# A change to a kernel

A Trainium2 kernel in raw Bass. Each change is traced through the code before it is run; then its result is given, and at the end why.

## The inputs

From the reference program:

~~~python
D_MODEL = 1024
BATCH = 1
SEQ = 256
DEPTH = 2
DEC_BATCH = 1
DEC_SEQ = 64
PAST_LEN = 256
CHUNK = 64
D_PLE = 256
N_ATT = (DEPTH + 1) // 2
N_REC = DEPTH // 2
HEAD_DIM = 64
FOX_HEADS = 8
Q_BLOCK = 128
SWA_HEADS = 8
SWA_KV_HEADS = 2
SWA_GROUP = SWA_HEADS // SWA_KV_HEADS
WINDOW = 128
WINDOW_CHUNKS = WINDOW // CHUNK
ML_HEADS = 4
ML_QK = 128
ML_V = 256
D_FF = 4096
CONV_W = 3
EPS = 1e-6
NEG = -1e30
ATT_SIZES = (FOX_HEADS * HEAD_DIM, FOX_HEADS * HEAD_DIM, FOX_HEADS * HEAD_DIM, FOX_HEADS, SWA_HEADS * HEAD_DIM, SWA_KV_HEADS * HEAD_DIM, SWA_KV_HEADS * HEAD_DIM)
REC_SIZES = (ML_HEADS * ML_QK, ML_HEADS * ML_QK, ML_HEADS * ML_V, ML_HEADS, ML_HEADS, ML_HEADS * ML_V)
ATT_IN = 3 * FOX_HEADS * HEAD_DIM + FOX_HEADS + SWA_HEADS * HEAD_DIM + 2 * SWA_KV_HEADS * HEAD_DIM
REC_IN = 2 * ML_HEADS * ML_QK + 2 * ML_HEADS * ML_V + 2 * ML_HEADS
ATT_OUT = (FOX_HEADS + SWA_HEADS) * HEAD_DIM
REC_OUT = ML_HEADS * ML_V
~~~

The reference program's inputs, by name, type and shape:

~~~text
x_prompt: float32 [1, 256, 1024]
x_sample: float32 [1, 64, 1024]
p_prompt: float32 [2, 1, 256, 256]
p_sample: float32 [2, 1, 64, 256]
cache_fox_k: float32 [1, 1, 256, 8, 64]
cache_fox_v: float32 [1, 1, 256, 8, 64]
cache_fox_logf: float32 [1, 1, 256, 8]
cache_swa_k: float32 [1, 1, 128, 2, 64]
cache_swa_v: float32 [1, 1, 128, 2, 64]
state_mlstm_c: float32 [1, 1, 4, 128, 256]
state_mlstm_n: float32 [1, 1, 4, 128]
state_mlstm_m: float32 [1, 1, 4]
state_ffn_conv: float32 [2, 1, 2, 4096]
ln_mix_pre: float32 [2, 1024]
ln_mix_post: float32 [2, 1024]
ln_ffn_pre: float32 [2, 1024]
ln_ffn_post: float32 [2, 1024]
w_att_in: float32 [1, 1024, 2312]
fox_fb: float32 [1, 8]
swa_sink: float32 [1, 8]
w_att_out: float32 [1, 1024, 1024]
w_rec_in: float32 [1, 1024, 3080]
rec_ig_b: float32 [1, 4]
rec_fg_b: float32 [1, 4]
rec_norm: float32 [1, 1024]
w_rec_out: float32 [1, 1024, 1024]
w_ffn_up: float32 [2, 1024, 8192]
ffn_conv_w: float32 [2, 3, 4096]
ffn_conv_b: float32 [2, 4096]
w_ffn_down: float32 [2, 4096, 1024]
w_ple: float32 [2, 256, 1024]
w_ple_gate: float32 [2, 1024, 1024]
~~~

## The kernel

This version passes the check below. Parts that the changes do not touch are left out, as marked.

~~~python
from contextlib import ExitStack
import concourse.bass as bass
from concourse import mybir
ACT = mybir.ActivationFunctionType
ALU = mybir.AluOpType
F32 = mybir.dt.float32
F32R = mybir.dt.float32r
X = mybir.AxisListType.X
P = 128
D = 1024
KT = D // P
TP, TS = 256, 64
T = TP + TS
# ... lines 14 to 16 left out
PAST = 256
HD = 64
NH = 8
MH, DK, DV = 4, 128, 256
EPS = 1e-6
NEG = -1e30
R = 4
TOK = [(0, 128), (128, 128), (256, 64)]
ATT_COLS = [P * j for j in range(12)] + [1544 + P * j for j in range(6)]
REC_COLS = [P * j for j in range(8)] + [2056 + P * j for j in range(8)] + [1024 + P * j for j in range(8)]
UNITS, at = {}, 0
for l, n_in in ((0, len(ATT_COLS)), (1, len(REC_COLS))):
    for name, n in ((f"in{l}", n_in), (f"out{l}", 8), (f"up{l}", 2 * FT), (f"down{l}", FT), (f"ple{l}", 2), (f"gate{l}", 8)):
        UNITS[name] = at
        at += n
N_UNITS = at
AHEAD = 3
# ... lines 34 to 55 left out
def recurrent_events():
# ... lines 57 to 61 left out
    for h in range(MH):
        halves = [("half", 18 + 2 * h + n // 2, n % 2) for n in range(4)] if h < MH - 1 else []
        out += [("vtok", h, t) for t in range(3)]
        for piece in (("chunk", h, 0), ("half",), ("chunk", h, 1), ("intra", h, 0), ("chunk", h, 2), ("half",), ("chunk", h, 3),
                      ("intra", h, 1), ("chunk", h, 4), ("intra", h, 2), ("half",), ("half",), ("heads", h)):
            if piece == ("half",):
                out += [halves.pop(0)] if halves else []
# ... lines 69 to 78 stand in the diff
        elif e[0] == "values" and e[1] % 6 == 0:
# ... lines 80 to 101 left out
NORMS = {f"{stage}{l}": 4 * l + i for l in range(2) for i, stage in enumerate(("mixpre", "mixpost", "ffnpre", "ffnpost"))}
def eights(stage, j):
    return 8 * (NORMS[stage] // 2) + j + 1
def encoder_step(nc, I, O):
    ctx = ExitStack()
    with ctx:
# ... lines 108 to 110 left out
        def sem(name):
            if name not in made:
                made[name] = ctx.enter_context(nc.semaphore(name))
            return made[name]
# ... lines 115 to 120 left out
        scr0 = base + 8 * T * 4
        scr1 = base + FT * T * 4 + 24 * T * 4
        OH, OL = FH[:, 0:8, :], FL[:, 24:32, :]
        cursor = [scr0]
        def scratch(name, shape, dt=F32):
            n = 4
            for s in shape[1:]:
                n *= s
            a = cursor[0]
            cursor[0] += (n + 31) // 32 * 32
            assert cursor[0] <= scr1, (name, cursor[0] - scr1)
            return nc_at(name, shape, dt, offset=a)
        xtok = scratch("xtok", [P, 3, D])
        petok = scratch("petok", [P, 2, 3, 256])
        prow = scratch("prow", [P, 2, P])
        nrow = scratch("nrow", [P, 2, P])
        pef = scratch("pef", [P, 4, T])
        wnr = scratch("wnr", [P, 2, KT, 8])
# ... lines 139 to 151 stand in the diff
        kdup = scratch("kdup", [P, 2, T])
# ... lines 153 to 156 left out
        kcs = scratch("kcs", [P, P])
# ... lines 158 to 160 left out
        FrowR = scratch("FrowR", [104, TP + PAST + TS], F32R)
# ... lines 162 to 168 left out
        cursor[0] = scr0
# ... lines 170 to 191 left out
        mix = sb("mix", [P, KT, T])
        sqb = sb("sqb", [P, KT, T])
# ... lines 194 to 201 left out
        diag = cv[:].rearrange("p s t -> p (s t)")[:, 0:3 * P].rearrange("p (t c) -> p t c", t=3)
        rstd = sb("rstd", [P, T])
        rstd2 = sb("rstd2", [P, T])
        PC = sb("PC", [P, 2, P])
        NC = sb("NC", [P, 2, P])
        cs = sb("cs", [P, 4, FT])
        csT = sb("csT", [P, P])
        peH = sb("peH", [P, 4, T], F32R)
        peL = sb("peL", [P, 4, T], F32R)
        wnH = sb("wnH", [P, 2, KT, 8], F32R)
        wnL = sb("wnL", [P, 2, KT, 8], F32R)
        ident = sb("ident", [P, P])
        ones = sb("ones", [P, P])
# ... lines 215 to 220 left out
        rcol = sb("rcol", [P, 3])
        bcol = sb("bcol", [8, 4])
        sgb = us
        bank = [ctx.enter_context(nc.psum_tensor(f"bank{i}", [P, 512], F32)) for i in range(8)]
        raw_landed = [sem(f"raw_landed{i}") for i in range(R)]
        hi_ready, lo_ready, unit_used = sem("hi_ready"), sem("lo_ready"), sem("unit_used")
        bank_done = [sem(f"bank_done{i}") for i in range(4)]
        def gid(name, i=0):
            return GROUPS[name, i]
        def gbank(g):
            return bank[g % 4]
        READ = {}
# ... lines 233 to 239 stand in the diff
            read_by(name, signal, n)
        for i in range(6):
            READ[gid("y", i)] = ("ytok", i + 1)
# ... lines 243 to 250 stand in the diff
        for l in range(2):
# ... lines 252 to 263 left out
        for gi in range(len(GROUPS)):
# ... lines 265 to 267 left out
        def bank_free(eng, g):
            if g >= 4:
                name, value = READ[g - 4]
                eng.wait_ge(sem(name), value)
        def bank_full(eng, g, it=0):
            signal, value = FULL[g]
            eng.wait_ge(signal, value + it)
# ... lines 275 to 288 left out
                eng.wait_ge(sem("sq"), 8 * NORMS[stage] + j + 1)
# ... lines 290 to 348 left out
        def _(pool):
# ... lines 350 to 363 left out
            par, ld_pe, ld_cache = sem("ld_par1"), sem("ld_pe"), sem("ld_cache")
# ... lines 365 to 367 left out
            for i, nm in enumerate(("ln_mix_pre", "ln_mix_post", "ln_ffn_pre", "ln_ffn_post")):
                pool.dma_start(nrow[64 + 8 * i:72 + 8 * i, 1, :], I[nm][1].rearrange("(j c) -> j c", c=P)).then_inc(par, 16)
            pool.dma_start(nrow[96:104, 1, :], I["rec_norm"][0].rearrange("(j c) -> j c", c=P)).then_inc(par, 16)
            for l in range(2):
                pool.dma_start(petok[:, l, 0:2, :], I["p_prompt"][l, 0].rearrange("(t p) d -> p t d", p=P)).then_inc(ld_pe, 16)
                pool.dma_start(petok[0:TS, l, 2, :], I["p_sample"][l, 0]).then_inc(ld_pe, 16)
            pool.dma_start(kcache[:], I["cache_fox_k"][0, 0].rearrange("(t p) h d -> p t (h d)", p=P)).then_inc(ld_cache, 16)
            pool.dma_start(vcache[:], I["cache_fox_v"][0, 0].rearrange("(t p) h d -> p t (h d)", p=P)).then_inc(ld_cache, 16)
            pool.dma_start(kcs[:], I["cache_swa_k"][0, 0].rearrange("p h d -> p (h d)")).then_inc(ld_cache, 16)
            pool.dma_start(vcs[:], I["cache_swa_v"][0, 0].rearrange("p h d -> p (h d)")).then_inc(ld_cache, 16)
            pool.dma_start(clf[:], I["cache_fox_logf"][0, 0].rearrange("(t p) h -> p t h", p=P)).then_inc(ld_cache, 16)
            pool.dma_start(sinkb[:], I["swa_sink"][0:1, :].to_broadcast([P, NH])).then_inc(ld_cache, 16)
            pool.dma_start(bcol[:, 0:1], I["fox_fb"].rearrange("a h -> h a"), allow_slow_non_contiguous=True).then_inc(ld_cache, 16)
            pool.dma_start(bcol[0:4, 1:2], I["rec_ig_b"].rearrange("a h -> h a"), allow_slow_non_contiguous=True).then_inc(ld_cache, 16)
            pool.dma_start(bcol[4:8, 1:2], I["rec_fg_b"].rearrange("a h -> h a"), allow_slow_non_contiguous=True).then_inc(ld_cache, 16)
            link(g.memset(Ut[:], 1.0))
            link(g.affine_select(out=Ut[:], in_=Ut[:], compare_op=ALU.is_ge, fill=0.0, base=0, pattern=[[1, P]], channel_multiplier=-1))
            link(g.tensor_copy(Ub[:], Ut[:]))
            link(g.memset(Ub[0:64, 64:128], 0.0))
# ... lines 387 to 398 left out
            n_st = [0]
# ... lines 400 to 402 left out
            def inverse_rms(stage):
                pool.wait_ge(sem("ms"), NORMS[stage] + 1)
# ... lines 405 to 411 stand in the diff
                    pool.wait_ge(sem("post_odd"), k)
                    g.tensor_tensor(xT[:, j, :], xT[:, j, :], mix[:, j, :], ALU.add).then_inc(sem("x_odd"), 1)
            inverse_rms("mixpre0")
            for l in range(2):
                if l == 0:
                    pool.wait_ge(ld_cache, 16 * 9)
                    store(O["s_swa_k"][0, 0, 0:64].rearrange("p h d -> p (h d)"), kcs[64:128, :])
                    store(O["s_swa_v"][0, 0, 0:64].rearrange("p h d -> p (h d)"), vcs[64:128, :])
                    pool.wait_ge(sem("lf_tok"), 1)
                    store(O["p_fox_logf"][0, 0].rearrange("(t p) h -> p t h", p=P), lftok[:, 0:2, :])
                    store(O["s_fox_logf"][0, 0], lftok[0:TS, 2, :])
# ... lines 423 to 433 left out
                else:
# ... lines 435 to 449 left out
                    store(O["p_ml_m"][0], mprev[0:1, 5, :])
# ... lines 451 to 460 stand in the diff
                        pool.wait_ge(sem(f"us{l}"), it * 2 + (s + 1))
                        g.tensor_tensor(fb[:, s, 0:TP], cv[:, s, 0:TP], us[:, s, 0:TP], ALU.mult)
                        g.tensor_tensor(fb[:, s, TP:T], cv[:, s, TP + 2:T + 2], us[:, s, TP:T], ALU.mult)
                        tail = gp[:, s, 192:324].rearrange("p (b r) -> p b r", b=2)[:, :, 64:66]
                        dst = cs[:, :, bass.ds(it * 2 + s, 1)].rearrange("p (b r) j -> p b (r j)", b=2)
# ... lines 466 to 473 left out
        def _(pe):
# ... lines 475 to 498 left out
            def stats(stage):
                for j in (0, KT - 1):
                    if j:
                        pe.wait_ge(sem("sq"), 8 * NORMS[stage] + KT)
                    else:
                        pe.wait_ge(sem("sq_added"), (KT - 2) * (NORMS[stage] + 1))
                    for t, c in enumerate((0, P, T - P)):
                        m = mmul(bank[4][:, t:t + 1], sqb[:, j, c:c + P], ones[:, 0:1], start=j == 0 and t == 0, stop=j > 0,
# ... lines 507 to 516 stand in the diff
                for t, (t0, n) in enumerate(TOK):
                    m = trans(gbank(gi)[:, t0:t0 + n], src(t, n)[:, col * P:(col + 1) * P], ident[0:n, 0:n])
# ... lines 519 to 536 stand in the diff
                pe.wait_ge(sem("narrow_split"), 1)
                out = gbank(gi)[0:8, 0:T]
                for k in range(KT):
                    mmul(out, wnH[:, l, k, :], hH[:, k, :], start=k == 0, stop=False)
                    mmul(out, wnH[:, l, k, :], hL[:, k, :], start=False, stop=False)
                    m = mmul(out, wnL[:, l, k, :], hH[:, k, :], start=False, stop=k == KT - 1)
                m.then_inc(bank_done[gi % 4], 1)
# ... lines 544 to 548 left out
            def input_attention():
                ahead([UNITS["in0"] + i for i in range(AHEAD)], [gid("in0", i) for i in range(AHEAD)], hH, hL,
# ... lines 551 to 577 stand in the diff
# ... lines 578 to 588 left out
            def turn_forget():
                pe.wait_ge(sem("lf_ready"), 1)
                for t, (t0, n) in enumerate(TOK):
                    m = trans(bank[5][0:n, t * 8:t * 8 + 8], lfz[:, 0, t0:t0 + n], ident[0:8, 0:8])
                m.then_inc(sem("lf_tr"), 1)
# ... lines 594 to 616 left out
                pe.wait_ge(sem("in_read0"), 12 if kind < 2 else 18)
# ... lines 618 to 626 left out
                    pe.wait_ge(sem("in_read0"), 18)
# ... lines 628 to 777 left out
            for l in range(2):
# ... lines 779 to 782 left out
                for i in range(8):
                    gi = gid(f"out{l}", i)
                    bank_free(pe, gi)
                    unit(UNITS[f"out{l}"] + i, gbank(gi)[:, 0:T], OH, OL,
                         hook=(lambda k: pe.wait_ge(sem(f"o_lo{l}"), k + 1)) if i == 0 else None)
                stats(f"mixpost{l}")
                spread_rms(f"mixpost{l}")
                u0, g0 = UNITS[f"up{l}"], gid(f"up{l}", 0)
                ahead(range(u0, u0 + AHEAD), range(g0, g0 + AHEAD), hH, hL,
                      lambda k: pe.wait_ge(sem("h_lo"), eights(f"ffnpre{l}", k)))
                stats(f"ffnpre{l}")
                bank_free(pe, g0 + 3)
# ... lines 795 to 801 left out
                for i in range(8):
# ... lines 803 to 807 left out
                    if i == 0:
                        gi = gid(f"cs{l}", 0)
                        bank_free(pe, gi)
                        trans(gbank(gi)[:, 0:P], cs[:].rearrange("p a j -> p (a j)"), ident[:]).then_inc(bank_done[gi % 4], 1)
                stats(f"ffnpost{l}")
                for i in range(8):
                    if i == 3:
                        spread_rms(f"ffnpost{l}")
                    gi = gid(f"ple{l}", i)
                    bank_free(pe, gi)
                    u = UNITS[f"ple{l}"] + i // 4
# ... lines 819 to 847 left out
        def _(act):
# ... lines 849 to 856 stand in the diff
            act.dma_start(wnr[:, 1], I["w_rec_in"][0][:, 2048:2056].rearrange("(k p) c -> p k c", p=P)).then_inc(sem("ld_narrow"), 16)
            def hi(u, it=None):
                if it is None:
                    if u >= N_UNITS:
                        return
                    act.wait_ge(raw_landed[u % R], 16 * (u // R + 1))
                    if u >= R:
                        act.wait_ge(unit_used, u - R + 1)
                else:
                    act.wait_ge(raw_landed[u % R], it * 16 + 16 * (u // R + 1))
                    act.wait_ge(unit_used, it * 4 + (u - R + 1))
                A(wh[:, u % R, :], raw[:, u % R, :], ACT.Copy).then_inc(hi_ready, 1)
# ... lines 869 to 874 stand in the diff
                n = TOK[t][1]
                bank_full(act, gi)
                dst = (Vtok, Ktok, Stok)[kind]
# ... lines 878 to 898 left out
            def o_hi(j):
                gi = gid("o", j)
                bank_full(act, gi)
                A(OH[:, j, :], gbank(gi)[:, 0:T], ACT.Copy).then_inc(sem("o_hi0"), 1)
            def input_attention():
# ... lines 904 to 931 stand in the diff
# ... lines 932 to 943 left out
            def input_recurrent():
# ... lines 945 to 948 left out
                for e in recurrent_events():
# ... lines 950 to 1009 left out
                    elif name == "heads":
                        for v in range(2):
# ... lines 1012 to 1018 stand in the diff
# ... lines 1019 to 1021 left out
# ... lines 1022 to 1030 stand in the diff
                act.wait_ge(sem(f"scratch_out{l}"), 1)
                u0 = UNITS[f"up{l}"]
# ... lines 1033 to 1045 left out
                u0 = UNITS[f"down{l}"]
                for i in range(8):
                    for q in range(4):
# ... lines 1049 to 1056 stand in the diff
                    bank_full(act, gi)
                    A(sqb[:, i, :], gbank(gi)[:, 0:T], ACT.Copy).then_inc(sem(f"ple_sb{l}"), 1)
# ... lines 1059 to 1066 stand in the diff
                x_hi(0)
# ... lines 1068 to 1091 left out
        def _(dve):
            V = nc.vector
            def lo(u, it=None):
                if it is None:
                    if u >= N_UNITS:
                        return
                    dve.wait_ge(hi_ready, u + 1)
                else:
                    dve.wait_ge(hi_ready, it * 4 + (u + 1))
                V.tensor_tensor(wl[:, u % R, :], raw[:, u % R, :], wh[:, u % R, :].bitcast(F32), ALU.subtract).then_inc(lo_ready, 1)
            def prenorm_lo(stage, l, j, col):
                dve.wait_ge(sem("h_hi"), eights(stage, j))
                V.scalar_tensor_tensor(out=hL[:, j, :], in0=xT[:, j, :], scalar=NC[:, l, col + j:col + j + 1],
                                       in1=hH[:, j, :].bitcast(F32), op0=ALU.mult, op1=ALU.subtract).then_inc(sem("h_lo"), 1)
            def mean_square(stage):
                dve.wait_ge(sem("sq_sum"), NORMS[stage] + 1)
                V.tensor_scalar(ms[:], bank[4][:, 0:3], 1.0 / D, EPS, ALU.mult, ALU.add).then_inc(sem("ms"), 1)
# ... lines 1109 to 1127 stand in the diff
                        low(j - 2)
# ... lines 1129 to 1132 left out
            def scaled(l, i, dst, rows=slice(0, P), factor=None, src_rows=None, last=True, name=None):
# ... lines 1134 to 1137 left out
                else:
                    ins = V.scalar_tensor_tensor(out=dst, in0=src, scalar=factor, in1=rstd[sr, :], op0=ALU.mult, op1=ALU.mult)
# ... lines 1140 to 1142 left out
            def narrow(l, z):
                bank_full(dve, gid(f"narrow{l}", 0))
                s = sem(f"narrow_step{l}")
                scaled(l, 0, z[:, 0, :], rows=slice(0, 8), last=False, name=f"narrow{l}").then_inc(s, 1)
                dve.wait_ge(s, 1)
                V.tensor_scalar(z[:, 0, :], z[:, 0, :], bcol[:, l:l + 1], None, ALU.add).then_inc(s, 1)
                dve.wait_ge(s, 2)
                k = 1 if l == 0 else 2
                V.scalar_tensor_tensor(out=z[:, k, :], in0=z[:, 0, :], scalar=-1.0, in1=z[:, 0, :], op0=ALU.mult, op1=ALU.max)\
                    .then_inc(sem("lf_abs" if l == 0 else "mlf_abs"), 1)
                V.tensor_scalar(z[:, 2 if l == 0 else 1, :], z[:, 0, :], 0.0, None, ALU.min).then_inc(s, 1)
            def in0_read(i):
                bank_full(dve, gid("in0", i))
                if i < 4:
                    scaled(0, i, mix[:, i, :], factor=HD ** -0.5)
                elif i < 8:
                    scaled(0, i, kT[:, i - 4, :])
                elif i < 12:
                    scaled(0, i, sqb[:, i - 8, :])
                elif i < 16:
                    scaled(0, i, mix[:, i - 8, :], factor=HD ** -0.5)
                elif i == 16:
                    for half in range(2):
                        for g in range(2):
                            scaled(0, i, kdup[64 * half:64 * half + 64, g, :], src_rows=slice(64 * g, 64 * g + 64), last=False)
                    scaled(0, i, kplain[:])
                else:
                    scaled(0, i, sqb[:, 4, :])
# ... lines 1171 to 1193 left out
            def o_lo(j):
# ... lines 1195 to 1213 stand in the diff
                                wnH[:].rearrange("p a b c -> p (a b c)").bitcast(F32), ALU.subtract).then_inc(sem("narrow_split"), 1)
                mean_square("mixpre0")
# ... lines 1216 to 1271 stand in the diff
                        if e[1]:
# ... lines 1273 to 1282 left out
            def input_recurrent():
# ... lines 1284 to 1329 left out
                    link(V.tensor_tensor(fl["t0"], fl["bt"], fl["mu"], ALU.add))
# ... lines 1331 to 1349 left out
                for e in recurrent_events():
                    name, a = e[0], e[1:]
# ... lines 1352 to 1358 stand in the diff
                        if i:
# ... lines 1360 to 1443 left out
            for l in range(2):
# ... lines 1445 to 1450 left out
                dve.wait_ge(sem(f"mix_{l}"), 8)
# ... lines 1452 to 1458 stand in the diff
                    for s in range(2):
# ... lines 1460 to 1462 left out
                        V.tensor_copy(gp[:, s, 258:260], hist)
# ... lines 1464 to 1470 stand in the diff
                                                   in1=cv[:, s, :], op0=ALU.mult, op1=ALU.add).then_inc(sem(f"conv{l}"), 1)
# ... lines 1472 to 1475 left out
                        lo(u0 + 2 * s + 1 + R, it)
# ... lines 1477 to 1484 stand in the diff
                dve.wait_ge(sem(f"mixf_{l}"), 8)
# ... lines 1486 to 1519 left out
    arrays, ins = {}, {}
# ... lines 1521 to 1523 left out
        ins[name] = nc.dram_tensor(f"in_{name}", a.shape, F32, kind="ExternalInput").ap()
# ... lines 1525 to 1528 left out
~~~

## The check

Each version is built for the chip and then run in the instruction-level simulator with its race detector on. The run must end, and the outputs must be finite and agree with the reference within bounds. A version can fail by a data race, a semaphore race, a deadlock, NaN or inf, wrong values, a read of memory that it has not written, or a refusal by the build. The simulator fills memory that was never written with NaN and refuses most reads of bytes that still belong to an earlier tile. The race detector takes semaphore waits and drains, with what follows from them, as order. Queue order serves between TensorE's matmuls and transposes, except in the row-tile case below; on another engine it does not order a compute instruction's write after an earlier compute instruction's read, whatever the distance. It also counts as data races, when nothing orders them, two engines on one PSUM bank and 32-partition quadrant, reads included; two matmuls from different row tiles of one tiling mode into one bank and quadrant; and two Pool instructions in which different Q7 cores both read or both write the same 16 partitions, the cores being counted from each operand's start partition. A wait on an engine's compute instruction covers its earlier compute instructions. Most reads of SBUF or PSUM bytes last written under another tensor's name are refused, padding included.

## Change 1, to the kernel above

~~~diff
--- before.py
+++ after.py
@@ -69,10 +69,13 @@
             else:
                 out.append(piece)
     return out
+TURNS_AT = {4: [("par", 2), ("par", 3)], 5: [("pe", 0), ("pe", 1)], 6: [("narrow0", 0)], 7: [("pe", 2), ("pe", 3)],
+            8: [("cache", 0), ("cache", 1)], 9: [("cache", 2), ("cache", 3)], 11: [("cache", 4)]}
 def group_order():
-    o = [("par", 0), ("par", 1)] + [("x", j) for j in range(KT)] + [("in0", i) for i in range(4)]
-    o += [("par", 2), ("par", 3)] + [("pe", i) for i in range(4)] + [("cache", i) for i in range(5)]
-    o += [("in0", 4), ("in0", 5), ("narrow0", 0)] + [("in0", i) for i in range(6, 12)] + [("tok", t) for t in range(3)]
+    o = [("x", j) for j in range(4)] + [("par", 1)] + [("x", j) for j in range(4, KT)] + [("par", 0)] + [("in0", i) for i in range(4)]
+    for i in range(4, 12):
+        o += TURNS_AT.get(i, []) + [("in0", i)]
+    o += [("tok", t) for t in range(3)]
     for e in attention_events():
         if e[0] == "half" and e[2] == 0:
             o.append(("in0", e[1]))
@@ -139,13 +142,14 @@
         kcache = scratch("kcache", [P, 2, 512])
         startup_end = cursor[0]
         cursor[0] = scr0
+        Frow = scratch("Frow", [NH, TP + PAST + TS])
+        lfz = scratch("lfz", [NH, 3, T])
         kcT = scratch("kcT", [P, 4, PAST])
         kcdup = scratch("kcdup", [P, 2, P])
+        assert cursor[0] <= scr0 + 3 * D * 4
         Ktok = scratch("Ktok", [P, 3, 512])
         Vtok = scratch("Vtok", [P, 3, 512])
         Stok = scratch("Stok", [P, 3, 256])
-        Frow = scratch("Frow", [NH, TP + PAST + TS])
-        lfz = scratch("lfz", [NH, 3, T])
         PT = scratch("PT", [P, 4, 384])
         cursor[0] = max(cursor[0], startup_end)
         kT = scratch("kT", [P, 4, T])
@@ -233,7 +237,9 @@
         def read_by(name, signal, n, first=1):
             for i in range(n):
                 READ[gid(name, i)] = (signal, first + i)
-        for name, signal, n in (("x", "x_in", 8), ("par", "par_in", 4), ("pe", "pe_f", 4), ("cache", "cache_read", 5), ("in0", "in_read0", 18),
+        for n, i in enumerate((1, 0, 2, 3)):
+            READ[gid("par", i)] = ("par_in", n + 1)
+        for name, signal, n in (("x", "x_in", 8), ("pe", "pe_f", 4), ("cache", "cache_read", 5), ("in0", "in_read0", 18),
                                 ("narrow0", "narrow_step0", 1), ("tok", "tok_read", 9), ("o", "o_lo0", 8), ("in1", "in_read1", 24),
                                 ("narrow1", "narrow_step1", 1), ("ktok", "ktok_read", 3), ("vtok", "vtok_read", 12), ("intra", "Y", 12),
                                 ("heads", "mo_f", 8)):
@@ -243,8 +249,8 @@
         for l in range(2):
             for name, signal, n in (("cs", "csT", 1), ("ple", "ple_sb", 8), ("gate", "sigm", 8)):
                 read_by(f"{name}{l}", f"{signal}{l}", n)
-            read_by(f"out{l}", "sq", 8, 8 * NORMS[f"mixpost{l}"] + 1)
-            read_by(f"down{l}", "sq", 8, 8 * NORMS[f"ffnpost{l}"] + 1)
+            read_by(f"out{l}", f"mix_{l}", 8)
+            read_by(f"down{l}", f"mixf_{l}", 8)
             for i in range(2 * FT):
                 READ[gid(f"up{l}", i)] = (("us" if i % 2 else "gp") + str(l), i // 2 + 1)
         FULL, uses = {}, [0] * 4
@@ -405,7 +411,7 @@
                 g.tensor_tensor(rcol[:], ms[:], cst[:, 2:5], ALU.pow).then_inc(sem("rcol"), 1)
             def post_odd(stage):
                 inverse_rms(stage)
-                pool.wait_ge(sem("rstd"), NORMS[stage] + 1)
+                pool.wait_ge(sem("rms_copied"), NORMS[stage] // 2 + 1)
                 for j in range(1, KT, 2):
                     k = 4 * (NORMS[stage] // 2) + j // 2 + 1
                     g.tensor_tensor(mix[:, j, :], mix[:, j, :], rstd2[:], ALU.mult).then_inc(sem("post_odd"), 1)
@@ -451,10 +457,10 @@
                     store(O["s_ml_m"][0], mz[0:1, 3, 0:4])
                 add_squares(pool, g, f"mixpost{l}")
                 post_odd(f"mixpost{l}")
+                pool.wait_ge(st, 16 * n_st[0])
+                pool.sem_inc(sem(f"scratch_out{l}"), 1)
                 add_squares(pool, g, f"ffnpre{l}")
                 inverse_rms(f"ffnpre{l}")
-                pool.wait_ge(st, 16 * n_st[0])
-                pool.sem_inc(sem(f"scratch_out{l}"), 1)
                 with pool.Fori(0, FT // 2) as it:
                     for s in range(2):
                         pool.wait_ge(sem(f"gelu{l}"), it * 2 + (s + 1))
@@ -507,10 +513,10 @@
                                  skip_group_check=True)
                 m.then_inc(sem("sq_sum"), 1)
             def spread_rms(stage):
-                pe.wait_ge(sem("diag"), NORMS[stage] + 1)
-                mmul(bank[5][:, 0:P], ones[:], diag[:, 0, :], start=True, stop=True)
-                mmul(bank[5][:, P:2 * P], ones[:], diag[:, 1, :], start=True, stop=True)
-                mmul(bank[5][:, TP:T], ones[:], diag[:, 2, 64:128], start=True, stop=True).then_inc(sem("rms_rows"), 1)
+                for t, (t0, n) in enumerate(TOK):
+                    pe.wait_ge(sem("diag"), 3 * NORMS[stage] + t + 1)
+                    m = mmul(bank[5][:, t0:t0 + n], ones[:], diag[:, t, P - n:P], start=True, stop=True)
+                m.then_inc(sem("rms_rows"), 1)
             def rms_at(stage, at):
                 return lambda k: spread_rms(stage) if k == at else None
             def turn_rows(gi, n_rows, src, col):
@@ -519,18 +525,22 @@
                 m.then_inc(bank_done[gi % 4], 1)
             pe.wait_ge(sem("const"), 1)
             pe.wait_ge(sem("const_step"), 3)
-            def parameters(l):
-                pe.wait_ge(sem(f"ld_par{l}"), 16 * (7 + l))
-                for i, (rows, n) in enumerate(((prow, P), (nrow, 96 + 8 * l))):
-                    gi = gid("par", 2 * l + i)
-                    bank_free(pe, gi)
-                    trans(gbank(gi)[:, 0:n], rows[0:n, l, :], ident[0:n, 0:n]).then_inc(bank_done[gi % 4], 1)
-            parameters(0)
+            def parameters(i):
+                l, rows = i // 2, (prow, nrow)[i % 2]
+                n = (P, 96 + 8 * l)[i % 2]
+                gi = gid("par", i)
+                bank_free(pe, gi)
+                trans(gbank(gi)[:, 0:n], rows[0:n, l, :], ident[0:n, 0:n]).then_inc(bank_done[gi % 4], 1)
             pe.wait_ge(sem("ld_x"), 48)
             for j in range(KT):
                 gi = gid("x", j)
                 bank_free(pe, gi)
                 turn_rows(gi, T, lambda t, n: xtok[0:n, t, :], j)
+                if j == 3:
+                    pe.wait_ge(sem("ld_norms0"), 16 * 5)
+                    parameters(1)
+            pe.wait_ge(sem("ld_par0"), 16 * 2)
+            parameters(0)
             def narrow(l):
                 gi = gid(f"narrow{l}", 0)
                 bank_free(pe, gi)
@@ -551,27 +561,33 @@
                       lambda k: pe.wait_ge(sem("h_lo"), eights("mixpre0", k)))
                 stats("mixpre0")
                 in_unit(0, 3, rms_at("mixpre0", 6))
-                parameters(1)
-                pe.wait_ge(sem("ld_pe"), 64)
-                for i in range(4):
-                    gi = gid("pe", i)
-                    bank_free(pe, gi)
-                    turn_rows(gi, T, lambda t, n: petok[0:n, i // 2, t, :], i % 2)
-                pe.wait_ge(sem("ld_cache"), 16 * 9)
-                for j in range(5):
-                    gi = gid("cache", j)
-                    bank_free(pe, gi)
-                    for t in range(2 if j < 4 else 1):
-                        m = trans(gbank(gi)[:, t * P:(t + 1) * P], kcache[:, t, j * P:(j + 1) * P] if j < 4 else kcs[:], ident[:])
-                    m.then_inc(bank_done[gi % 4], 1)
                 for i in range(4, 12):
+                    for kind, j in TURNS_AT.get(i, []):
+                        if kind == "narrow0":
+                            narrow(0)
+                            continue
+                        if kind == "par":
+                            if j == 2:
+                                pe.wait_ge(sem("ld_par1"), 16 * 8)
+                            parameters(j)
+                            continue
+                        gi = gid(kind, j)
+                        bank_free(pe, gi)
+                        if kind == "pe":
+                            if j == 0:
+                                pe.wait_ge(sem("ld_pe"), 64)
+                            turn_rows(gi, T, lambda t, n: petok[0:n, j // 2, t, :], j % 2)
+                        else:
+                            if j == 0:
+                                pe.wait_ge(sem("ld_cache"), 16 * 9)
+                            for t in range(2 if j < 4 else 1):
+                                m = trans(gbank(gi)[:, t * P:(t + 1) * P], kcache[:, t, j * P:(j + 1) * P] if j < 4 else kcs[:], ident[:])
+                            m.then_inc(bank_done[gi % 4], 1)
+                    if i == 8:
+                        turn_forget()
+                    elif i == 10:
+                        sum_forget()
                     in_unit(0, i)
-                    if i == 5:
-                        narrow(0)
-                    elif i == 7:
-                        turn_forget()
-                    elif i == 9:
-                        sum_forget()
                 for t in range(3):
                     turn_tok(t)
                 pe.wait_ge(sem("F_rows"), 1)
@@ -849,8 +865,8 @@
             A = nc.scalar.activation
             par = sem("ld_par0")
             for i, nm in enumerate(("ln_mix_pre", "ln_mix_post", "ln_ffn_pre", "ln_ffn_post")):
-                act.dma_start(nrow[64 + 8 * i:72 + 8 * i, 0, :], I[nm][0].rearrange("(j c) -> j c", c=P)).then_inc(par, 16)
-            act.dma_start(nrow[0:64, 0, :], I["state_ffn_conv"][0, 0].rearrange("r (j c) -> (r j) c", c=P)).then_inc(par, 16)
+                act.dma_start(nrow[64 + 8 * i:72 + 8 * i, 0, :], I[nm][0].rearrange("(j c) -> j c", c=P)).then_inc(sem("ld_norms0"), 16)
+            act.dma_start(nrow[0:64, 0, :], I["state_ffn_conv"][0, 0].rearrange("r (j c) -> (r j) c", c=P)).then_inc(sem("ld_norms0"), 16)
             act.dma_start(prow[0:96, 0, :], I["ffn_conv_w"][0].rearrange("t (j c) -> (t j) c", c=P)).then_inc(par, 16)
             act.dma_start(prow[96:128, 0, :], I["ffn_conv_b"][0].rearrange("(j c) -> j c", c=P)).then_inc(par, 16)
             act.dma_start(wnr[:, 0], I["w_att_in"][0][:, 1536:1544].rearrange("(k p) c -> p k c", p=P)).then_inc(sem("ld_narrow"), 16)
@@ -869,6 +885,9 @@
             def prenorm(l, j, col):
                 A(hH[:, j, :], xT[:, j, :], ACT.Copy, scale=NC[:, l, col + j:col + j + 1]).then_inc(sem("h_hi"), 1)
                 A(sqb[:, j, :], xT[:, j, :], ACT.Square).then_inc(sem("sq"), 1)
+            def rms_for_pool(stage):
+                act.wait_ge(sem("rms_rows"), NORMS[stage] + 1)
+                A(rstd2[:], bank[5][:, 0:T], ACT.Copy).then_inc(sem("rms_copied"), 1)
             def tok_copy(i):
                 kind, t = i // 3, i % 3
                 gi = gid("tok", i)
@@ -904,28 +923,29 @@
                 for j in range(KT):
                     act.wait_ge(sem("x_in"), j + 1)
                     if j == 0:
-                        act.wait_ge(sem("par_in"), 2)
+                        act.wait_ge(sem("par_in"), 1)
                     prenorm(0, j, 64)
+                hi(AHEAD)
                 act.wait_ge(sem("ld_narrow"), 32)
                 A(wnH[:].rearrange("p a b c -> p (a b c)"), wnr[:].rearrange("p a b c -> p (a b c)"), ACT.Copy).then_inc(sem("narrow_hi"), 1)
                 act.wait_ge(sem("const2"), 1)
                 for r0 in range(0, P, 32):
                     ins = A(selR[r0:r0 + 8, :], ident[0:8, 0:8], ACT.Copy)
                 ins.then_inc(sem("sel"), 1)
-                for i in range(4):
+                for i in range(12):
+                    if i == 11:
+                        act.wait_ge(sem("Frow"), 1)
+                        A(FrowR[0:8, :], Frow[:], ACT.Copy)
+                        A(FrowR[64:72, :], Frow[:], ACT.Copy).then_inc(sem("Frow_hi"), 1)
                     hi(i + R)
-                act.wait_ge(sem("pe_f"), 4)
-                A(peH[:].rearrange("p a t -> p (a t)"), pef[:].rearrange("p a t -> p (a t)"), ACT.Copy).then_inc(sem("pe_hi"), 1)
-                for i in range(4, 12):
-                    hi(i + R)
+                    if i == 8:
+                        act.wait_ge(sem("pe_f"), 4)
+                        A(peH[:].rearrange("p a t -> p (a t)"), pef[:].rearrange("p a t -> p (a t)"), ACT.Copy).then_inc(sem("pe_hi"), 1)
                     if i == 6:
                         act.wait_ge(sem("lf_abs"), 1)
                         A(lfz[:, 1, :], lfz[:, 1, :], ACT.Exp, scale=-1.0).then_inc(sem("lf_exp"), 1)
                         act.wait_ge(sem("lf_exp"), 1)
                         A(lfz[:, 1, :], lfz[:, 1, :], ACT.Ln, bias=cst[0:8, 1:2]).then_inc(sem("lf_ln"), 1)
-                act.wait_ge(sem("Frow"), 1)
-                A(FrowR[0:8, :], Frow[:], ACT.Copy)
-                A(FrowR[64:72, :], Frow[:], ACT.Copy).then_inc(sem("Frow_hi"), 1)
                 for t in range(3):
                     tok_copy(t)
                 for e in attention_events():
@@ -1012,7 +1032,7 @@
                             j = 2 * a[0] + v
                             act.wait_ge(sem("mo_f"), j + 1)
                             A(OH[:, j, :], obuf[:, v, :], ACT.Copy).then_inc(sem("o_hi1"), 1)
-            for u in range(R):
+            for u in range(AHEAD):
                 hi(u)
             for l in range(2):
                 if l == 0:
@@ -1022,9 +1042,10 @@
                 for i in range(8):
                     gi = gid(f"out{l}", i)
                     bank_full(act, gi)
+                    A(sqb[:, i, :], gbank(gi)[:, 0:T], ACT.Square).then_inc(sem("sq"), 1)
                     A(mix[:, i, :], gbank(gi)[:, 0:T], ACT.Copy, scale=NC[:, l, 72 + i:73 + i]).then_inc(sem(f"mix_{l}"), 1)
-                    A(sqb[:, i, :], gbank(gi)[:, 0:T], ACT.Square).then_inc(sem("sq"), 1)
                     hi(UNITS[f"out{l}"] + i + R)
+                rms_for_pool(f"mixpost{l}")
                 for j in range(KT):
                     x_added(act, f"mixpost{l}", j)
                     prenorm(l, j, 80)
@@ -1049,8 +1070,8 @@
                         if q == 3:
                             gi = gid(f"down{l}", i)
                             bank_full(act, gi)
+                            A(sqb[:, i, :], gbank(gi)[:, 0:T], ACT.Square).then_inc(sem("sq"), 1)
                             A(mix[:, i, :], gbank(gi)[:, 0:T], ACT.Copy, scale=NC[:, l, 88 + i:89 + i]).then_inc(sem(f"mixf_{l}"), 1)
-                            A(sqb[:, i, :], gbank(gi)[:, 0:T], ACT.Square).then_inc(sem("sq"), 1)
                         hi(u0 + 4 * i + q + R)
                 def ple_copy(i):
                     gi = gid(f"ple{l}", i)
@@ -1059,8 +1080,10 @@
                 def x_hi(i):
                     x_added(act, f"ffnpost{l}", i)
                     A(OH[:, i, :], xT[:, i, :], ACT.Copy).then_inc(sem(f"xs_hi{l}"), 1)
-                for i in range(4):
+                for i in range(3):
                     ple_copy(i)
+                rms_for_pool(f"ffnpost{l}")
+                ple_copy(3)
                 hi(UNITS[f"ple{l}"] + R)
                 ple_copy(4)
                 ple_copy(5)
@@ -1109,19 +1132,18 @@
             def rms_diagonal(stage):
                 dve.wait_ge(sem("rcol"), NORMS[stage] + 1)
                 for t in range(3):
-                    ins = V.tensor_scalar(diag[:, t, :], ident[:], rcol[:, t:t + 1], None, ALU.mult)
-                ins.then_inc(sem("diag"), 1)
-            def rms_rows(stage, dst):
+                    V.tensor_scalar(diag[:, t, :], ident[:], rcol[:, t:t + 1], None, ALU.mult).then_inc(sem("diag"), 1)
+            def rms_rows(stage):
                 dve.wait_ge(sem("rms_rows"), NORMS[stage] + 1)
-                V.tensor_copy(dst[:], bank[5][:, 0:T]).then_inc(sem("rstd"), 1)
-                dve.wait_ge(sem("rstd"), NORMS[stage] + 1)
+                V.tensor_copy(rstd[:], bank[5][:, 0:T]).then_inc(sem("rstd"), 1)
+                dve.wait_ge(sem("rstd"), NORMS[stage] // 2 + 1)
             def postnorm(stage, low):
                 mean_square(stage)
                 rms_diagonal(stage)
-                rms_rows(stage, rstd2)
+                dve.wait_ge(sem("rms_rows"), NORMS[stage] + 1)
                 k0 = 4 * (NORMS[stage] // 2)
                 for j in range(0, KT, 2):
-                    V.tensor_tensor(mix[:, j, :], mix[:, j, :], rstd2[:], ALU.mult).then_inc(sem("post_even"), 1)
+                    V.tensor_tensor(mix[:, j, :], mix[:, j, :], bank[5][:, 0:T], ALU.mult).then_inc(sem("post_even"), 1)
                     dve.wait_ge(sem("post_even"), k0 + j // 2 + 1)
                     V.tensor_tensor(xT[:, j, :], xT[:, j, :], mix[:, j, :], ALU.add).then_inc(sem("x_even"), 1)
                     if j:
@@ -1195,19 +1217,26 @@
                 dve.wait_ge(sem("o_hi0"), j + 1)
                 V.tensor_tensor(OL[:, j, :], gbank(gid("o", j))[:, 0:T], OH[:, j, :].bitcast(F32), ALU.subtract).then_inc(sem("o_lo0"), 1)
             def input_attention():
-                for u in range(R):
-                    lo(u)
-                for i, dst in enumerate((PC, NC)):
+                def par_in(i):
                     bank_full(dve, gid("par", i))
-                    n = (P, 96)[i]
-                    V.tensor_copy(dst[:, 0, 0:n], gbank(gid("par", i))[:, 0:n]).then_inc(sem("par_in"), 1)
-                for j in range(KT):
+                    n = (P, 96 + 8 * (i // 2))[i % 2]
+                    V.tensor_copy((PC, NC)[i % 2][:, i // 2, 0:n], gbank(gid("par", i))[:, 0:n]).then_inc(sem("par_in"), 1)
+                def x_in(j):
                     gi = gid("x", j)
                     bank_full(dve, gi)
                     V.tensor_copy(xT[:, j, :], gbank(gi)[:, 0:T]).then_inc(sem("x_in"), 1)
-                    if j:
-                        prenorm_lo("mixpre0", 0, j - 1, 64)
-                prenorm_lo("mixpre0", 0, 7, 64)
+                for j in range(4):
+                    x_in(j)
+                par_in(1)
+                for j in range(4, 7):
+                    lo(j - 4)
+                    x_in(j)
+                    prenorm_lo("mixpre0", 0, j - 4, 64)
+                x_in(7)
+                par_in(0)
+                for j in range(3, 8):
+                    prenorm_lo("mixpre0", 0, j, 64)
+                lo(AHEAD)
                 add_squares(dve, V, "mixpre0")
                 dve.wait_ge(sem("narrow_hi"), 1)
                 V.tensor_tensor(wnL[:].rearrange("p a b c -> p (a b c)"), wnr[:].rearrange("p a b c -> p (a b c)"),
@@ -1216,56 +1245,58 @@
                 lo(4)
                 rms_diagonal("mixpre0")
                 lo(5)
-                rms_rows("mixpre0", rstd)
+                rms_rows("mixpre0")
                 in0_read(0)
                 in0_read(1)
                 in0_read(2)
                 lo(6)
                 in0_read(3)
                 lo(7)
-                for i, dst in enumerate((PC, NC)):
-                    bank_full(dve, gid("par", 2 + i))
-                    n = (P, 104)[i]
-                    V.tensor_copy(dst[:, 1, 0:n], gbank(gid("par", 2 + i))[:, 0:n]).then_inc(sem("par_in"), 1)
-                for i in range(4):
-                    bank_full(dve, gid("pe", i))
-                    V.tensor_copy(pef[:, i, :], gbank(gid("pe", i))[:, 0:T]).then_inc(sem("pe_f"), 1)
-                for j in range(4):
-                    bank_full(dve, gid("cache", j))
-                    V.tensor_copy(kcT[:, j, :], gbank(gid("cache", j))[:, 0:PAST]).then_inc(sem("cache_read"), 1)
-                gi = gid("cache", 4)
-                bank_full(dve, gi)
-                for half in range(2):
-                    for g in range(2):
-                        ins = V.tensor_copy(kcdup[64 * half:64 * half + 64, g, :], gbank(gi)[64 * g:64 * g + 64, 0:P])
-                ins.then_inc(sem("cache_read"), 1)
-                dve.wait_ge(sem("pe_hi"), 1)
-                V.tensor_tensor(peL[:].rearrange("p a t -> p (a t)"), pef[:].rearrange("p a t -> p (a t)"),
-                                peH[:].rearrange("p a t -> p (a t)").bitcast(F32), ALU.subtract).then_inc(sem("pe_split"), 1)
-                dve.wait_ge(sem("pe_split"), 1)
                 for i in range(4, 12):
-                    in0_read(i)
-                    lo(i + R)
-                    if i == 5:
-                        narrow(0, lfz)
-                    elif i == 6:
+                    for kind, j in TURNS_AT.get(i, []):
+                        if kind == "narrow0":
+                            narrow(0, lfz)
+                            continue
+                        if kind == "par":
+                            par_in(j)
+                            continue
+                        gi = gid(kind, j)
+                        bank_full(dve, gi)
+                        if kind == "pe":
+                            V.tensor_copy(pef[:, j, :], gbank(gi)[:, 0:T]).then_inc(sem("pe_f"), 1)
+                        elif j < 4:
+                            V.tensor_copy(kcT[:, j, :], gbank(gi)[:, 0:PAST]).then_inc(sem("cache_read"), 1)
+                        else:
+                            for half in range(2):
+                                for g in range(2):
+                                    ins = V.tensor_copy(kcdup[64 * half:64 * half + 64, g, :], gbank(gi)[64 * g:64 * g + 64, 0:P])
+                            ins.then_inc(sem("cache_read"), 1)
+                    if i == 7:
                         dve.wait_ge(sem("lf_ln"), 1)
                         dve.wait_ge(sem("narrow_step0"), 3)
                         V.tensor_tensor(lfz[:, 0, :], lfz[:, 2, :], lfz[:, 1, :], ALU.subtract).then_inc(sem("lf_ready"), 1)
-                    elif i == 7:
+                    elif i == 8:
                         dve.wait_ge(sem("lf_tr"), 1)
                         V.tensor_copy(lftok[:, 0:2, :], bank[5][:, 0:16].rearrange("p (t h) -> p t h", t=2))
                         V.tensor_copy(lftok[0:64, 2, :], bank[5][0:64, 16:24]).then_inc(sem("lf_tok"), 1)
                     elif i == 9:
+                        dve.wait_ge(sem("pe_hi"), 1)
+                        V.tensor_tensor(peL[:].rearrange("p a t -> p (a t)"), pef[:].rearrange("p a t -> p (a t)"),
+                                        peH[:].rearrange("p a t -> p (a t)").bitcast(F32), ALU.subtract).then_inc(sem("pe_split"), 1)
+                        dve.wait_ge(sem("pe_split"), 1)
+                    elif i == 10:
                         dve.wait_ge(sem("F_sums"), 1)
                         V.tensor_copy(Ftok[:, 0:2, :], bank[6][:, 0:16].rearrange("p (t h) -> p t h", t=2))
                         V.tensor_copy(Ftok[0:64, 2, :], bank[6][0:64, 16:24])
                         V.tensor_scalar(Frow[:, 0:256], bank[7][0:8, 0:256], -1.0, None, ALU.mult)
                         V.tensor_scalar(Frow[:, 256:576], bank[5][0:8, 0:320], -1.0, None, ALU.mult).then_inc(sem("Frow"), 1)
-                dve.wait_ge(sem("Frow_hi"), 1)
-                dve.wait_ge(sem("sel"), 1)
-                V.tensor_tensor(FrowR[32:40, :], Frow[:], FrowR[0:8, :].bitcast(F32), ALU.subtract)
-                V.tensor_tensor(FrowR[96:104, :], Frow[:], FrowR[64:72, :].bitcast(F32), ALU.subtract).then_inc(sem("F_rows"), 1)
+                    elif i == 11:
+                        dve.wait_ge(sem("Frow_hi"), 1)
+                        dve.wait_ge(sem("sel"), 1)
+                        V.tensor_tensor(FrowR[32:40, :], Frow[:], FrowR[0:8, :].bitcast(F32), ALU.subtract)
+                        V.tensor_tensor(FrowR[96:104, :], Frow[:], FrowR[64:72, :].bitcast(F32), ALU.subtract).then_inc(sem("F_rows"), 1)
+                    in0_read(i)
+                    lo(i + R)
                 for e in attention_events():
                     if e[0] == "scores":
                         scores_moved(e[1])
@@ -1352,7 +1383,7 @@
                     if name == "unit":
                         i = a[0]
                         if i == 1:
-                            rms_rows("mixpre1", rstd)
+                            rms_rows("mixpre1")
                             in1_read(0)
                         elif i == 0:
                             lo(u0 + R)
@@ -1452,7 +1483,8 @@
                 postnorm(f"mixpost{l}", lambda j: prenorm_lo(f"ffnpre{l}", l, j, 80))
                 mean_square(f"ffnpre{l}")
                 rms_diagonal(f"ffnpre{l}")
-                rms_rows(f"ffnpre{l}", rstd)
+                lo(UNITS[f"up{l}"] + R)
+                rms_rows(f"ffnpre{l}")
                 dve.wait_ge(sem(f"scratch_out{l}"), 1)
                 u0, g0 = UNITS[f"up{l}"], gid(f"up{l}", 0)
                 with dve.Fori(0, FT // 2) as it:
@@ -1464,7 +1496,6 @@
                         bank_full(dve, ga, it * 4)
                         V.tensor_tensor(gp[:, s, 2:258], gbank(ga)[:, 0:TP], rstd[:, 0:TP], ALU.mult)
                         V.tensor_tensor(gp[:, s, 260:324], gbank(ga)[:, TP:T], rstd[:, TP:T], ALU.mult).then_inc(sem(f"gp{l}"), 1)
-                        lo(u0 + 2 * s + R, it)
                         dve.wait_ge(sem(f"cv{l}"), it * 2 + (s + 1))
                         for tap in (1, 0):
                             V.scalar_tensor_tensor(out=cv[:, s, :], in0=gp[:, s, tap:tap + T + 2], scalar=PC[:, l, bass.ds(j + 32 * tap, 1)],
@@ -1477,8 +1508,10 @@
                         dve.wait_ge(sem(f"f_hi{l}"), it * 2 + (s + 1))
                         V.tensor_tensor(FL[:, bass.ds(j, 1), :].rearrange("p a t -> p (a t)"), fb[:, s, :],
                                         FH[:, bass.ds(j, 1), :].rearrange("p a t -> p (a t)").bitcast(F32), ALU.subtract).then_inc(sem(f"f_lo{l}"), 1)
+                        lo(u0 + 2 * s + 2 + R, it)
                 for i in range(32):
-                    lo(UNITS[f"down{l}"] + i + R)
+                    if i:
+                        lo(UNITS[f"down{l}"] + i + R)
                     if i == 4:
                         bank_full(dve, gid(f"cs{l}", 0))
                         V.tensor_copy(csT[:], gbank(gid(f"cs{l}", 0))[:, 0:P]).then_inc(sem(f"csT{l}"), 1)
~~~

### Trace

1. The hunks, in order.
- `TURNS_AT`, `group_order`: new group numbers, so new banks `g % 4` and new `READ[g - 4]`.
- Scratch: `Frow`, `lfz` move to `scr0`; new assert.
- `READ`: `par` order (1, 0, 2, 3); `out` and `down` are freed by `mix_l`, `mixf_l`.
- Pool: `post_odd` waits `rms_copied`; `scratch_out` moves earlier.
- PE: `spread_rms` waits `diag` per tile; `parameters(i)`; `ld_norms0`, `ld_par0`; turns interleaved with units 4 to 11.
- ACT: DMA semaphores split; new `rms_for_pool` reads `bank[5]`; `par_in` wait is 1; `hi(AHEAD)` moved; Square before Copy.
- DVE: `diag` rises three times a stage; `postnorm` reads `bank[5]`; `input_attention` reordered; `lo` calls of the up loop moved.

2. Scratch assert. Bytes per partition: `Frow` 576 × 4 = 2304, `lfz` 3 × 320 × 4 = 3840, `kcT` 4 × 256 × 4 = 4096, `kcdup` 2 × 128 × 4 = 1024. The sum is 11264 against 3 × 1024 × 4 = 12288, so the assert holds. The four tensors lie on `xtok` alone, and the total up to `PT` is unchanged. The first write there, `narrow(0, lfz)`, follows `bank_full` of a PE group issued after the `x` transposes that read `xtok`.

3. Group numbers: x0 to x3 are 0 to 3, par1 is 4, x4 to x7 are 5 to 8, par0 is 9, in0 0 to 3 are 10 to 13, par2 14, par3 15, in4 16, pe0 17, pe1 18, in5 19, narrow0 20, in6 21. Does PE issue them in this order? x0 to x3, `parameters(1)` at `j == 3`, x4 to x7, `parameters(0)`: it does. DVE reads x0 to x3, par1, x4 to x7, par0, so `par_in` is 1 after par1 and 2 after par0, as the new `READ` table has it. Group 8 waits on `par_in` 1, group 9 on `x_in` 5, and group 13 on `par_in` 2. All are produced before DVE can block on those groups.

4. DMA counts. Four norm loads and the conv state give `ld_norms0` = 80 = `16 * 5`. The two `prow` loads give `ld_par0` = 32. Both waits are full counts. `parameters(1)` has l = 0, `nrow`, n = 96, and rows 0 to 95 are loaded. ACT's `par_in` wait of 1 covers `NC[:, 0, 0:96]`, of which `prenorm(0, j, 64)` reads columns 64 to 71. DVE's `prenorm_lo` reads the same columns behind `h_hi`, which follows that wait.

5. Start-up deadlock? ACT runs hi(0) to hi(2), the prenorms, then hi(3). DVE runs lo(0) to lo(2) before x4 to x6 and lo(3) after the last `prenorm_lo`. PE's `ahead` needs units 0 to 2 and `h_lo`, all produced without unit 3. `hi_ready` and `lo_ready` still rise in unit order, so no cycle forms.

6. Forget chain. `hi(10)` at i = 6 waits `unit_used` ≥ 7, that is unit 6. PE does narrow0 and then in6, whose bank needs `pe_f` 1, given at DVE's i = 5. ACT then gives `lf_ln`. DVE at i = 7 copies pe2 and pe3, waits `lf_ln` and raises `lf_ready`. PE at i = 8 turns cache0 (group 25, needs `in_read0` 7) and cache1 (group 26, needs `pe_f` 3), then `turn_forget`; both are met. At i = 11 ACT waits `Frow`, raised at DVE's i = 10 after `F_sums`, which PE gives before in10. `pe_hi` follows hi(12), which needs unit 8, and DVE waits for it at i = 9. The chain closes. The body of `sum_forget` is left out.

7. Counts of `diag`, `rstd`, `rms_copied`. `NORMS` runs 0 to 7. `diag` rises by 3 a stage, so stage 1 waits 4, 5, 6 and stage 7 waits 22, 23, 24. For t = 2, `diag[:, 2, 64:128]` goes to columns 256 to 319, as before. `rstd` now rises only at stages 0, 2, 4, 6, with waits 1, 2, 3, 4. `rms_copied` rises at stages 1, 3, 5, 7, with waits 1, 2, 3, 4. All agree; other waits on `rstd` or `diag`, if any, are left out.

8. Up loop. `lo(UNITS["up"] + R)` now stands before the loop. Trip 0 gives u0+5, u0+6 for s = 0 and u0+7, u0+8 for s = 1. With FT = 32 (8 × 4 down units), trip 15, s = 1 gives u0 + 8 + 60 = u0 + 68, which is down + R, the one that `if i:` skips. Each unit is split once and in order. The matching ACT loop is left out.

9. `out` and `down` banks. The Copy is now the last reader and raises `mix_l` or `mixf_l`, 1 to 8, as `read_by` expects. A wait on it covers the earlier Square. Does Pool see `mix` written? `rms_copied` comes from a later ACT instruction, so it covers all eight copies. DVE keeps its `mix_l` ≥ 8 wait.

10. `bank[5]` after a post norm. Are its two new readers ordered? For `mixpost0`, stage 1, PE's last matmul raises `rms_rows` to 2.
- ACT: `act.wait_ge(sem("rms_rows"), NORMS[stage] + 1)`, then `A(rstd2[:], bank[5][:, 0:T], ACT.Copy)`.
- DVE: `dve.wait_ge(sem("rms_rows"), NORMS[stage] + 1)`, then `V.tensor_tensor(mix[:, j, :], mix[:, j, :], bank[5][:, 0:T], ALU.mult)` for j = 0.

The DVE operand is legal, being one PSUM input. Both reads cover 128 partitions, columns 0 to 319, so all four quadrants. ACT's earlier waits (`bank_full` of `out`, `raw_landed`, `unit_used`) follow nothing of DVE's `postnorm` multiplies. DVE's waits from `mix_0` up to j = 0 are `mix_0`, `sq_sum`, `rcol` and `rms_rows`. `mix_0` = 8 comes from an ACT instruction before the copy; `rcol` comes from Pool's `inverse_rms`, which precedes its `rms_copied` wait. DVE never waits on `rms_copied`, and ACT waits on no `post_even` before the copy. The Trainium skill, "PSUM — Partial Sum Buffer", states that ScalarE and VectorE on one bank and quadrant at once collide, reads against reads included, and the check counts that pair as a data race. Nothing orders the two reads, on any schedule.

11. The same pair recurs at `ffnpost0`, `mixpost1` and `ffnpost1`. The earlier `scratch_out` still follows `pool.wait_ge(st, 16 * n_st[0])`, and no printed store lies between its old and new places.

12. Weighing. The counts, groups and scratch layout of steps 2 to 9 close on the printed lines. The unordered ACT and DVE reads of `bank[5]` in step 10 are certain and are first met at `mixpost0`. An earlier fault could come only from the lines left out. The forecast is a data race, a PSUM bank conflict on `bank[5]`.

Verdict before the run: it fails with a data race (chance of passing: 4 in 100).

### Result

The version failed with a data race.

~~~text
RaceCondition: Single-core race (core 0)
READ(bcol) without proper synchronization with prior op WRITE(bcol) that updates ld_cache to 112, but this READ only waited on ld_cache >= 0. The prior op is SDMA packets on SWDGE queue 0 (qPoolDynamic) engines 0,1,2,3,4,5,6,7 (#18 on engine 0).
Prior Instruction I-488 :  PL DMACopy out=[dt.float32@bcol_set:[[4, 8], [1, 1]]] in=[dt.float32@in_fox_fb_set:[[1, 8], [1, 1]]] queue=qPoolDynamic mode=Copy oob_is_err=True cce_op=AluOpType.bypass single_packet=False ant_dge_precooked=False  update:S[ld_cache]+=16
Current Instruction I-7795 : DVE TensorScalarPtr wait:S[narrow_step0]>=1 out=[dt.float32@lfz_59_set:[[960, 8], [1, 320]]] in=[dt.float32@lfz_59_set:[[960, 8], [1, 320]], dt.float32@bcol_set:[[4, 8], [1, 1]]] op0=AluOpType.add reverse0=False op1=AluOpType.bypass reverse1=False apply_transpose=False is_tensor_scalar_addr=False is_scalar_tensor_tensor=False is_tensor_tensor_scan=False negate_second_output=False  update:S[narrow_step0]++1
~~~

## Trying a fix

DVE instruction I-7795 is the bias add in `narrow(0, lfz)`. It waits for `narrow_step0` 1 but not for I-488, the `fox_fb` load that writes `bcol` and raises `ld_cache` to 112. Before the change, DVE's cache copies preceded `narrow` and followed PE turns behind `ld_cache` 144. `TURNS_AT` puts narrow0 at 6 and the first cache turns at 8, so that order is lost. On `ld_cache`, DVE must wait for all nine loads, 16 * 9; any smaller count could mix loads. Waiting just before `narrow` keeps the new order and also covers `bcol` column 1 for layer 1. Separately, step 10's `bank[5]` reads remain unordered: `postnorm` can wait for `rms_copied`, which itself follows `rms_rows`. That one line serves all four post norms.

~~~diff
--- before.py
+++ after.py
@@ -1141,5 +1141,5 @@
                 mean_square(stage)
                 rms_diagonal(stage)
-                dve.wait_ge(sem("rms_rows"), NORMS[stage] + 1)
+                dve.wait_ge(sem("rms_copied"), NORMS[stage] // 2 + 1)
                 k0 = 4 * (NORMS[stage] // 2)
                 for j in range(0, KT, 2):
@@ -1256,4 +1256,5 @@
                     for kind, j in TURNS_AT.get(i, []):
                         if kind == "narrow0":
+                            dve.wait_ge(sem("ld_cache"), 16 * 9)
                             narrow(0, lfz)
                             continue
~~~

The `ld_cache` wait orders the bias read after every load, and Pool issues those loads without needing DVE. ACT's copy precedes DVE's multiplies, and the next `diag` covers both before PE rewrites `bank[5]`. The printed waits before `rms_for_pool` need no multiply of `postnorm`, so no cycle appears there. The risk lies in left-out code: ACT's up loop must likely call `hi` for unit up + R before it waits for `gp`. Passing is more likely than not. Chance of passing: 75 in 100.

The patched version passed the check.

The pass confirms the `bcol` wait. Neither failing run nor pass tests the `bank[5]` hunk alone, and the patched version was not run on a chip. The patch cures the fault but adds order: `narrow` needs only the `fox_fb` load, yet waits for all nine, and VectorE's even multiplies no longer overlap ScalarE's copy. The forecast's word on ScalarE's up loop guessed at left-out lines; the run ended without deadlock.

## Why change 1 failed

The rule is the check's: a read of bytes that a DMA wrote must be ordered after that DMA by semaphore waits or drains, with what follows from them; here that was a chain of waits back to `ld_cache`. Before the change, `bank_full` carried that chain. Pool's own `ld_cache` wait comes after `inverse_rms("mixpre0")`, so `rcol` does not carry it either. The Trainium skill, "DMA: Bandwidth & Descriptors", states that only the full completion increment shows a DMA's data has landed, so a chip can read stale bias too.

The trace in hindsight. The forecast named the right kind of failure by another cause. Step 10 decided it on ScalarE and VectorE both reading `bank[5]`; the run stopped earlier, on `bcol`, so no run reported that conflict, though the patched version orders the two reads.

Step 12 is false: "An earlier fault could come only from the lines left out". The `bcol` loads, the read in `narrow` and the moved `ld_cache` wait are all printed. Steps 3 and 6 numbered `narrow0` 20 and cache0 25 correctly, but never listed what the `16 * 9` wait had covered.

Steps 5, 6, 7 and 8 rested on left-out lines (`ahead`, `sum_forget`, other waits, `FT` and the ScalarE loop), so step 12 also claims too much where it says that steps 2 to 9 "close on the printed lines".

To carry over. When a reordering moves a DMA-semaphore wait later in an engine's stream, or a reader ahead of it, list every tensor loaded under that semaphore. Check each reader that now runs ahead of the wait, including readers on other engines that were ordered only through it.
